# A change to a kernel

A Trainium2 kernel in raw Bass. Each change is traced through the code before it is run; then its result is given, and at the end why.

## The inputs

From the reference program:

~~~python
D_MODEL = 1024
BATCH = 1
SEQ = 512
DEPTH = 1
D_MIX = D_MODEL
DN_WIDTH = D_MIX // 2
DN_HEAD_K = 128
DN_HEAD_V = 128
DN_HEADS = DN_WIDTH // DN_HEAD_V
CONV_WIDTH = 4
CHUNK = 64
DF_WIDTH = D_MIX - DN_WIDTH
DF_HEAD_QK = 64
DF_HEAD_V = 2 * DF_HEAD_QK
DF_HEADS = DF_WIDTH // DF_HEAD_V
Q_BLOCK = 128
EPS = 1e-6
DN_QK = DN_HEADS * DN_HEAD_K
DN_V = DN_HEADS * DN_HEAD_V
DF_QK = DF_HEADS * 2 * DF_HEAD_QK
DF_V = DF_HEADS * DF_HEAD_V
COL_SIZES = (DN_QK, DN_QK, DN_V, DN_V, DN_HEADS, DN_HEADS, DF_QK, DF_QK, DF_V, DF_V)
IN_COLS = sum(COL_SIZES)
COL_OFFSETS = tuple(int(o) for o in np.cumsum(COL_SIZES)[:-1])
N_META = 16
D_FF = 2816
RET_HEADS = 4
RET_DK = 256
RET_DV = 512
RET_CHUNK = 128
ATT_HEADS = 8
ATT_DH = 128
IDX_HEADS = 8
IDX_DH = 64
TOPK_MAX = 256
DSA_QBLOCK = 32
ROPE_THETA = 10000.0
RET_QK = RET_HEADS * RET_DK
RET_V = RET_HEADS * RET_DV
ATT_W = ATT_HEADS * ATT_DH
IDX_Q = IDX_HEADS * IDX_DH
D_IN = sum(IN_SPLITS)
_drawn_inputs = setup_inputs
def setup_inputs(seed=0):
    out = dict(first_inputs(seed))
    for name, value in second_inputs(seed + 1).items():
        if name != "x":
            out[name + "_2"] = value
    return out
def setup_inputs(seed=0):
    import zlib
    import numpy as np
    out = dict(_drawn_inputs(seed))
    spreads = {}
    factors = {'q_gain': 2.765,
     'k_gain': 3.041,
     'lambda_q1': 8.0,
     'lambda_k1': 8.0,
     'lambda_k2': 21.64,
     'df_out_gain': 2.93,
     'ffn1_norm_2': 5.893,
     'mix_norm_2': 4.23,
     'ffn2_norm_2': 7.811,
     'final_norm_2': 8.269,
     'lambda_q2': 3.98}
    for name, (base, spread) in spreads.items():
        noise = np.random.default_rng([zlib.crc32(name.encode()), seed]).standard_normal(out[name].shape)
        drawn = base * np.exp(spread * noise) if base else spread * noise
        out[name] = __import__('jax').numpy.asarray(drawn.astype(out[name].dtype))
    for name, factor in factors.items():
        out[name] = (out[name] * factor).astype(out[name].dtype)
    return out
~~~

## The kernel

This version passes the check below. Parts that the changes do not touch are left out, as marked.

~~~python
from contextlib import ExitStack
import numpy as np
import concourse.bass as bass
from concourse import mybir
F32 = mybir.dt.float32
F32R = mybir.dt.float32r
ALU = mybir.AluOpType
ACT = mybir.ActivationFunctionType
AX = mybir.AxisListType
P = 128
D = 1024
KD = D // P
# ... lines 13 to 29 left out
RET_H = 4
# ... lines 31 to 41 left out
SQUARES_BEFORE_LAST = 1 + 3 * KD + RET_H * 8
SQUARES_BEFORE = [1, 1 + KD, 1 + 2 * KD + RET_H * 8]
# ... lines 44 to 47 left out
def results():
    r = []
    add = lambda key, blocks=0: r.append((key, blocks))
# ... lines 51 to 137 left out
    for hd in range(RET_H):
# ... lines 139 to 148 left out
        if hd + 1 < RET_H:
# ... lines 150 to 153 left out
        if hd + 1 < RET_H:
            add(("rn", hd))
    add(("gr", 0), 1)
    add(("rn", RET_H - 1))
    for j in range(1, GR_EARLY):
        add(("gr", j), 1)
    for j in range(KD):
        add(("wr", RET_H - 1, j), j % 2)
    for j in range(GR_EARLY, KD):
        add(("gr", j), 1)
    for j in range(KD):
        add(("mx", j), 1)
    ffn_results(add, 2)
    add(("norm", 5))
    return r
def ffn_jobs():
    jobs = []
    for p in range(1, KF // 2):
        jobs.append(("gate", p))
        if p % ROUND == 0:
            jobs += [("down", p // ROUND - 1, d) for d in range(KD // 2)]
        jobs.append(("up", p))
    return jobs
ROUND = 4
ROUNDS = KF // 2 // ROUND
REST = KF - 2 * ROUND * ROUNDS
JOBS = ffn_jobs()
MIX = 3
MIX_JOBS = [("rq", hd) for hd in range(1, RET_H)] + [("rg", hd, p) for hd in range(RET_H) for p in range(2)]
# ... lines 183 to 188 stand in the diff
RAWS = ["A11", "A12", "A22"]
SUMS = ["S1", "S2", "S3", "S4"]
BANKS = ["pa", "pe", "pb", "pc"]
FFN_RS = {1: 1, 2: 1}
SEEDS = ["P1", "P5", "P6", "P7"]
TOKEN_SUMS = ["T2", "T1", "T4", "T3"]
F_PARTS = ["B11", "B2", "T"]
PARTS_OF_FFN = len(F_PARTS) * ROUND * ROUNDS + REST
def f_part(i, pair, part):
    at = (i - 1) * PARTS_OF_FFN
    if pair < ROUND * ROUNDS:
        return at + len(F_PARTS) * pair + F_PARTS.index(part) + 1
    return at + len(F_PARTS) * ROUND * ROUNDS + 2 * (pair - ROUND * ROUNDS) + part + 1
def f_sum(i, pair):
    return (i - 1) * ROUND * ROUNDS + pair + 1
def job_at(i, n):
    return JOB_START[i] + n
def kept_at(job):
    return 2 * MIX_JOBS.index(job)
def product_at(i, n, name):
    return len(PRODUCTS) * job_at(i, n) + PRODUCTS.index(name) + 1
def operand_at(i, n, name):
    return len(OPERANDS) * job_at(i, n) + OPERANDS.index(name) + 1
def raw_low_at(i, n, name):
    return len(RAWS) * job_at(i, n) + RAWS.index(name) + 1
def sum_at(i, n, name):
    return len(SUMS) * job_at(i, n) + SUMS.index(name) + 1
def seed_at(i, n, name):
    return len(SEEDS) * job_at(i, n) + SEEDS.index(name) + 1
# ... lines 218 to 312 left out
    pair, r = divmod(s, PAIR_STEPS)
    return pair, r % 2, r // 2
def att_head(s):
    pair, j, _ = att_step(s)
# ... lines 317 to 338 left out
def fill_places():
    units, complete = {}, {}
    for g in range(ATT_H // 2):
        todo = projection_units(g + 1)
        cost, places, before = sum(u[3] for u in todo), PAIR_STEPS, 0
        for u in todo:
# ... lines 345 to 347 left out
            if u[0][0] != "ao" and (u is todo[-1] or todo[todo.index(u) + 1][0] != u[0]):
# ... lines 349 to 355 left out
TURNED = {k: i + 1 for i, k in enumerate(ROTATED)}
# ... lines 357 to 359 left out
for _key, _ in RESULTS:
# ... lines 361 to 366 left out
    elif _key in [("ho", i) for i in LATE_HEADS]:
        _p = (6 + LATE_HEADS.index(_key[1]), 1)
# ... lines 369 to 376 left out
    elif _key[0] in BANKS:
        _p = (BANKS.index(_key[0]) + (2 * (_key[2] % 2) if _key[0] in ("pb", "pc") else 0), 1)
# ... lines 379 to 412 left out
    elif _key[0] == "rn" and _key[1] + 1 < RET_H:
# ... lines 414 to 453 left out
def operand_place(i, n, name):
    o = (len(OPERANDS) * n + OPERANDS.index(name)) % (2 * RING)
# ... lines 456 to 485 left out
def rotations():
    pos = np.arange(TT, dtype=np.float32)
    def table(d, copies, signed):
        inv = np.float32(ROPE_THETA) ** (-np.arange(0, d, 2, dtype=np.float32) / np.float32(d))
        angle = (pos[:, None] * inv[None, :].astype(np.float32)).astype(np.float32).T
        cos, sin = np.cos(angle), np.sin(angle)
        cos = np.concatenate([cos] * copies)
        sin = np.concatenate([sin * (-1 if signed and k % 2 == 0 else 1) for k in range(copies)])
        return [cos, sin]
    t = table(128, 2, True) + table(64, 4, True) + table(256, 1, False)
    return np.ascontiguousarray(np.stack(t).transpose(1, 0, 2).astype(np.float32))
def retention_decay():
    out = np.zeros((P, RET_H, TT), np.float64)
    k, q = np.arange(P)[:, None], np.arange(TT)[None, :]
    for hd in range(RET_H):
# ... lines 501 to 513 left out
        self.engine, self.sem, self.count, self.last = engine, sem, 0, None
    def own(self, ins):
        self.count += 1
        ins.then_inc(self.sem, 1)
        self.last = (self.sem, self.count)
    def sig(self, ins, sem, value):
        ins.then_inc(sem, 1)
        self.last = (sem, value)
    def sync(self):
        self.engine.wait_ge(*self.last)
def build(nc, w_dram, x_dram, meta_dram, const_dram, small_dram, rot_dram, dec_dram, out_dram):
    with ExitStack() as ctx:
        def sb(name, shape, dt=F32, scope=ctx):
            return scope.enter_context(nc.sbuf_tensor(name, shape, dt))
        def sem(name):
            return ctx.enter_context(nc.semaphore(name))
# ... lines 530 to 555 left out
        with ExitStack() as scope:
# ... lines 557 to 559 left out
            t2_raw = sb("mix_sums", [P, KD // 2, 4, T // 2], F32, scope)
# ... lines 561 to 604 left out
        with ExitStack() as mix:
# ... lines 606 to 643 left out
            rqk_hi = mb("rqk_hi", [P, 4, TT], F32R)
            rqk_lo = mb("rqk_lo", [P, 4, TT], F32R)
# ... lines 646 to 725 left out
        s_gate = sem("gate_used")
        s_sigm = sem("att_gate_made")
        s_dec = sem("decay_loaded")
        s_rst = sem("ret_score_decayed")
        s_rsthi = sem("ret_score_hi_made")
        s_rstlo = sem("ret_score_lo_made")
        s_rqkhi = sem("ret_rotated_hi_made")
        s_rqklo = sem("ret_rotated_lo_made")
        s_rvhi = sem("ret_values_hi_made")
        s_y = sem("y_made")
        s_gained = sem("final_gain_in")
        s_rotd = sem("ret_rotated")
        s_rtt = sem("ret_rotation_loaded")
        s_out = sem("out_stored")
        s_hout = sem("h_stored")
        s_hback = sem("h_loaded")
        s_yaout = sem("att_out_stored")
        s_yaback = sem("att_out_loaded")
        s_kept = [sem(f"job_outputs_stored{i}") for i in range(2)]
        s_rql = sem("ret_queries_loaded")
        s_rgl = [sem(f"ret_gates_loaded{i}") for i in range(2)]
        s_rgs = sem("ret_gate_silu_made")
        s_t2raw = sem("mix_x_joined")
        s_t2sum = sem("mix_sums_made")
        s_t2hi = sem("mix_sums_hi_made")
        s_t2lo = sem("mix_sums_lo_made")
        rvm = const[:, CAUSAL:N_KEPT]
        kept_dram = nc.dram_tensor("kept", (P, 2 * len(MIX_JOBS), T), F32, kind="Internal").ap()
        h_dram = nc.dram_tensor("h_kept", (P, KD, T), F32, kind="Internal").ap()
        ya_dram = nc.dram_tensor("ya_kept", (P, KD, T), F32, kind="Internal").ap()
        def ret_scores(buffer, kt):
            at = sum(RET_WIDTHS[:kt])
            return buffer[:, at:at + RET_WIDTHS[kt]]
        residual_squares = [square[0][:], rs[0][:]]
        rs0, squares0 = dsz[:, 0, :], [dqk[:, k, :] for k in range(KD)]
        def out_made(a, k):
            return OUT_MADE[a] + sum(k1 <= k for _, k1 in OUT_PARTS[a])
        def halves(ap):
            return ap.rearrange("p (a c) -> p a c", a=2)
        def weight_part(i, n, name):
            if name in SUMS:
                return slot(("wx" if name == "S3" else "wy", i))[:, 0:512]
            b = FFN_FIRST[i] + 2 * n + (name[1] == "2")
            return w_raw[b % RING][:, (name[2] == "2") * 512:(name[2] == "2") * 512 + 512]
        def wait_kept(eng, n):
            eng.wait_ge(s_kept[n % 2], 16 * (n // 2 + 1))
        def staged(n):
# ... lines 773 to 775 left out
        def wait_f(eng, i, p, j):
# ... lines 777 to 779 left out
            n = JOBS.index(("up", p))
# ... lines 781 to 807 left out
        dnv = lambda name, n: n * len(DNV) + DNV.index(name) + 2
        block = ctx.enter_context(nc.Block())
        @block.sync
        def _(sp):
# ... lines 812 to 837 left out
            for a, (c0, c1) in enumerate(LAST_COLS):
# ... lines 839 to 842 left out
        def _(act):
# ... lines 844 to 903 left out
            def operand_high(i, n, name):
                j, cols = operand_place(i, n, name)
                o = len(OPERANDS) * n + OPERANDS.index(name)
# ... lines 907 to 1240 left out
            def rotate(key, half, w, heads=None):
                i = rot[0]
                wait_result(act, key)
                if i >= 2:
                    act.wait_ge(s_turned, i - 1)
                else:
                    act.wait_ge(s_sqd, made["sq"] - KD)
                for p in heads or range(0, P, 2 * half):
                    for a, b in ((p, p + half), (p + half, p)):
                        if w == T:
                            ins = nc.scalar.activation(square[i % 2][a:a + half, 0:T], slot(key)[b:b + half, 0:T], ACT.Copy)
                        else:
                            ins = nc.scalar.activation(halves(square[i % 2][:])[a:a + half], ps_all(key)[b:b + half], ACT.Copy)
                        A.own(ins) if (p, a) != (P - 2 * half, P - half) else A.sig(ins, s_rot, i + 1)
                rot[0] += 1
            ahead(("ik",))
            rsqrt(("norm", 2), 1.0 / D, TT)
            rotate(("ik",), 32, T, (64,))
            for j in range(4):
                x_high(2, 2 * j, 0, x2_hi)
                ahead(("iq", j))
                rotate(("iq", j), 32, T)
# ... lines 1263 to 1268 left out
            def projected(key):
                name, g = key[0], key[1]
                if name in ("aq", "ak"):
                    rotate(key, 64, T if name == "aq" else TT)
# ... lines 1273 to 1338 left out
                ahead(("ao", j))
                if j:
                    att_out_away(j - 1)
            att_out_away(KD - 1)
            def sigmoid(j):
                if j - 2 >= GR_EARLY:
                    act.wait_ge(s_gate, j - 1)
                copy_out(("gr", j), gates_kept[:, j, :] if j < GR_EARLY else square[j % 2][:, 0:T], ACT.Sigmoid)
            def keys_out(hd, j):
                copy_out(("rk", hd, j), rk_raw[:, j, :], w=TT)
            def rotated_high(hd, a):
                act.wait_ge(s_rotd, 2 * hd + a + 1)
                w = (T, TT)[a]
                for c in range(2):
                    A.sig(nc.scalar.activation(rqk_hi[:, 2 * a + c, 0:w], xt[c][:, 0:w], ACT.Copy), s_rqkhi, 4 * hd + 2 * a + c + 1)
            def values_out(hd):
                for i in range(2):
                    wait_result(act, ("rv", hd, i))
                    A.sig(nc.scalar.activation(rv[:, 2 * i:2 * i + 2, :].rearrange("p a c -> p (a c)"),
                                               slot(("rv", hd, i))[:, :], ACT.Copy), s_rvhi, 2 * hd + i + 1)
                A.sig(nc.scalar.activation(rvm[0:M, :], slot(("rv", hd, 2))[32:32 + M, 0:T], ACT.Copy), s_rvm, hd + 1)
            def mix_sum_high(pair):
                act.wait_ge(s_t2sum, pair + 1)
                nc.scalar.activation(t2_hi[:, pair], t2_raw[:, pair], ACT.Copy).then_inc(s_t2hi, 1)
            def mixer_jobs():
# ... lines 1364 to 1380 stand in the diff
                values_out(0)
                operand_high(i, 0, "A22")
                turn(i, 1)
                for n in range(len(MIX_JOBS)):
# ... lines 1385 to 1390 stand in the diff
                    if nxt:
                        operand_high(i, n + 1, "S1")
                    if n:
                        wait_evac(act, ("pb", i, n - 1))
                    copy_on(spare[:, 0:half], "pe", i, n, "P5")
                    if nxt:
                        operand_high(i, n + 1, "S2")
                    for taken in FREE["pc", i, n]:
                        wait_evac(act, taken)
                    copy_on(slot(("pc", i, n))[:, 0:half], "pb", i, n, "P6")
                    if nxt:
                        operand_high(i, n + 1, "A12")
                        operand_high(i, n + 1, "S3")
                    if n:
                        wait_evac(act, ("pe", i, n - 1))
                    copy_on(spare[:, HALF:HALF + half], "pc", i, n, "P7")
                    if nxt:
                        operand_high(i, n + 1, "S4")
                        operand_high(i, n + 1, "A22")
                    if n + 2 < len(MIX_JOBS):
                        turn(i, n + 2)
                made["w"], made["stop"] = FFN_FIRST[i] + FFN_BLOCKS[i], FFN_FIRST[2]
                w_split(made["w"] + RING - 1)
            def gates_in(hd):
                for p, buffer in enumerate((rg_early, rg_late)):
                    at = kept_at(("rg", hd, p))
                    wait_kept(act, at // 2)
                    act.dma_start(buffer[:], kept_dram[:, at:at + 2, :]).then_inc(s_rgl[p], 16)
            def queries_in(hd):
                at = kept_at(("rq", hd))
                wait_kept(act, at // 2)
                for j in range(2):
                    act.dma_start(square[j][:, 0:T], kept_dram[:, at + j, :]).then_inc(s_rql, 16)
            act.dma_start(rt_rot[:], rot_dram[:, 4:6]).then_inc(s_rtt, 16)
# ... lines 1425 to 1430 stand in the diff
                    w_split(BLOCK["rv", hd, 2] + RING + 1)
                    values_out(hd)
                    w_split(BLOCK["rv", hd, 2] + RING + 3)
                for kt in range(NQ):
                    act.wait_ge(s_rst, 5 * hd + kt + 1)
                    A.sig(nc.scalar.activation(ret_scores(rst_hi, kt), xt[kt % 2][:, 0:RET_WIDTHS[kt]], ACT.Copy),
                          s_rsthi, NQ * hd + kt + 1)
                act.wait_ge(s_rst, 5 * hd + 5)
                act.wait_ge(s_last, hd + 1)
                A.sig(nc.scalar.activation(rvm_parts[32:32 + M, :], rvm[0:M, :], ACT.Copy), s_rvmhi, 2 * hd + 1)
# ... lines 1441 to 1454 stand in the diff
                    for n in range(len(MIX_JOBS) - 2, len(MIX_JOBS)):
# ... lines 1456 to 1461 stand in the diff
                    nc.scalar.activation(buffer[:], buffer[:], ACT.Silu).then_inc(s_rgs, 1)
                if hd + 1 == RET_H:
                    for k in range(0, KD, 2):
                        act.dma_start(h[:, k:k + 2, TQ], h_dram[:, k:k + 2, :]).then_inc(s_hback, 16)
# ... lines 1466 to 1471 stand in the diff
            act.dma_start(ya_early[:], ya_dram[:, 0:GATES_KEPT, :]).then_inc(s_yaback, 16)
            act.dma_start(ya_late[:, 0:KD - GATES_KEPT, :], ya_dram[:, GATES_KEPT:KD, :]).then_inc(s_yaback, 16)
            made["table"] = None
            for j in range(1, GR_EARLY):
                ahead(("gr", j))
                sigmoid(j)
            for j in range(KD):
                ahead(("wr", RET_H - 1, j))
            for j in range(GR_EARLY, KD):
                ahead(("gr", j))
                if j == GR_EARLY:
                    x_high(2, 0, M, merged_hi)
                sigmoid(j)
                x_high(1, j - 1, M, merged_hi)
            x_high(1, KD - 1, M, merged_hi)
            for j in range(KD):
                ahead(("mx", j))
                if j:
                    x_high(1, j - 1, M)
# ... lines 1491 to 1499 left out
            for a, (c0, c1) in enumerate(LAST_COLS):
# ... lines 1501 to 1512 left out
        def _(dve):
            V = Own(dve, s_v)
            made = {"rs": 0, "x": 0, "acc": 0}
            def split(makers, c0=0, k0=0, hi=x_hi, lo=x_lo, ks=None):
                d0 = c0 if hi is x_hi else 0
                ks = ks or range(k0, k0 + len(makers))
                def low(m, k):
                    dve.wait_ge(s_xhi, m + 1)
                    V.sig(nc.vector.tensor_tensor(lo[:, k, d0:], xt[m % 2][:, c0:TT],
                                                  hi[:, k, d0:].bitcast(F32), ALU.subtract), s_xlo, m + 1)
                for i, maker in enumerate(makers):
# ... lines 1524 to 1550 left out
            for k in range(KD):
# ... lines 1552 to 1554 left out
                nc.vector.scalar_tensor_tensor(mixed_lo[:, k, :], h[:, k, TQ], sml("norm_gain", k), mixed_hi[:, k, :].bitcast(F32),
                                               ALU.mult, ALU.subtract).then_inc(s_ulo, 1)
# ... lines 1557 to 1570 left out
            def normed_low(k):
                dve.wait_ge(s_xhi, k + 1)
                V.sig(nc.vector.tensor_tensor(x_lo[:, k, M:TT], xt[k % 2][:, M:TT], x_hi[:, k, M:TT].bitcast(F32), ALU.subtract),
# ... lines 1574 to 1590 left out
            for j in range(12):
                if j == 11:
                    b = BLOCK[("ab",)]
                    dve.wait_ge(s_lo, LO_PIECES * (whole(b) + 1))
                    for i, w in enumerate((w_hi, w_lo)):
# ... lines 1596 to 1727 left out
            for n in range(NQ):
                tok = slice(n * P, n * P + P)
                if n == 1:
                    V.sync()
                    wait_evac(dve, ("lam",))
                    V.own(nc.vector.scalar_tensor_tensor(lamt[:, 4:5], lamt[:, 2:3], LAMBDA_INIT, lamt[:, 3:4], ALU.add, ALU.subtract))
# ... lines 1734 to 1737 left out
                V.own(nc.vector.tensor_tensor(DTt[:], heads(slot(("gcb", n))[:, 0:T]), per_token(sm[:, 0, n, :]), ALU.subtract))
# ... lines 1739 to 1764 left out
                for l in range(5):
# ... lines 1766 to 1774 left out
                    V.sig(nc.vector.tensor_tensor(U[:], U[:], heads(slot(("dU", n, l))[:, 0:T]), ALU.subtract), *evac_at(("dU", n, l)))
# ... lines 1776 to 1791 left out
                for c in range(2):
# ... lines 1793 to 1795 left out
                    if i:
                        wait_result(dve, ("wS", n, c))
                        V.sig(nc.vector.tensor_tensor(vnew[rr], u[rr], heads(slot(("wS", n, c))[rr, 0:T]), ALU.subtract), *evac_at(("wS", n, c)))
# ... lines 1799 to 1836 left out
            def x_low(j, c0):
                m = made["x"] - 1
                dve.wait_ge(s_xhi, m + 1)
                V.sig(nc.vector.tensor_tensor(x_lo[:, j, c0:TT], xt[m % 2][:, c0:TT], x_hi[:, j, c0:TT].bitcast(F32), ALU.subtract), s_xlo, m + 1)
            def x_sums(i, pair, c0):
                b11, b12, b21, b22 = (ts_raw[:, pair, t, 0:(TT - c0) // 2] for t in range(4))
                dve.wait_ge(s_tcopy, (i - 1) * KD + 2 * pair + 2)
                V.own(nc.vector.tensor_tensor(b22, b22, b12, ALU.subtract))
                V.own(nc.vector.tensor_tensor(b12, b12, b11, ALU.subtract))
                V.sync()
                V.own(nc.vector.tensor_tensor(b11, b22, b11, ALU.add))
                V.sync()
                V.sig(nc.vector.tensor_tensor(b21, b21, b11, ALU.subtract), s_tsum, (i - 1) * KD // 2 + pair + 1)
            def x_sums_low(i, pair, c0):
                half, at = (TT - c0) // 2, (i - 1) * KD // 2 + pair + 1
                dve.wait_ge(s_thi, at)
                V.sig(nc.vector.tensor_tensor(ts_lo[:, pair, :, 0:half], ts_raw[:, pair, :, 0:half],
                                              ts_hi[:, pair, :, 0:half].bitcast(F32), ALU.subtract), s_tlo, at)
# ... lines 1855 to 1889 left out
            def sum_low(i, n, name):
                j, cols = operand_place(i, n, name)
                dve.wait_ge(s_ohi, operand_at(i, n, name))
                V.sig(nc.vector.tensor_tensor(w_lo[j][:, cols], weight_part(i, n, name), w_hi[j][:, cols].bitcast(F32), ALU.subtract),
# ... lines 1894 to 1903 left out
            def second_sums(i, n):
                sum_low(i, n, "S1")
                weight_sum(i, n, "S2", weight_part(i, n, "S1"), weight_part(i, n, "A11"), ALU.subtract)
                weight_sum(i, n, "S3", weight_part(i, n, "A11"), slot(("wx", i))[:, 0:512], ALU.subtract)
            def third_sum(i, n):
                sum_low(i, n, "S2")
                weight_sum(i, n, "S4", weight_part(i, n, "A12"), weight_part(i, n, "S2"), ALU.subtract)
            def ffn(i, c0):
# ... lines 1912 to 1958 left out
                for n, job in enumerate(JOBS):
# ... lines 1960 to 1992 left out
                for j in range(2):
                    p, f = KF // 2 - 1, REST - 2 + j
                    dve.wait_ge(s_fhi, f_part(i, p, j))
                    V.sig(nc.vector.tensor_tensor(f_lo[:, f, 0:width], xt[j][:, 0:width], f_hi[:, f, 0:width].bitcast(F32), ALU.subtract),
# ... lines 1997 to 2025 left out
                for j in range(KD - 1 if i == 2 else KD):
                    down(("down", i, j), j, 0, w)
                    if i == 1:
# ... lines 2029 to 2031 left out
                        nc.vector.scalar_tensor_tensor(x_lo[:, j, :], h[:, j, :], sml("mix_gain", j), x_hi[:, j, :].bitcast(F32),
                                                       ALU.mult, ALU.subtract).then_inc(s_ulo, 1)
# ... lines 2034 to 2085 left out
            for j in range(5):
# ... lines 2087 to 2095 left out
                for k in ks:
                    dve.wait_ge(s_xhi, m0 + k + 1)
                    V.sig(nc.vector.tensor_tensor(x2_lo[:, k, :], xt[(m0 + k) % 2][:], x2_hi[:, k, :].bitcast(F32), ALU.subtract),
# ... lines 2099 to 2165 left out
            for s in range(ATT_STEPS + 3):
# ... lines 2167 to 2187 left out
                if s >= 3:
                    e = s - 3
                    n, key = att_step(e)[2], ("AV", e)
                    dve.wait_ge(s_athi, e + 1)
                    V.sig(nc.vector.tensor_tensor(att_lo[:, att_head(e), n * P:n * P + P], slot(key)[:, 0:P],
                                                  att_hi[:, att_head(e), n * P:n * P + P].bitcast(F32), ALU.subtract), *evac_at(key))
                for _ in range(TOP_WITHIN.get(s, 0)):
                    top([3])
                for key, _ in filled(s):
                    projected(key)
                for _ in range(TOP_BEHIND.get(s, 0)):
                    top([3])
                if s == ADMIT_STEP:
                    admit(3)
            dve.wait_ge(s_sigm, 1)
            for j in range(KD):
                key = ("ao", j)
                wait_result(dve, key)
                V.sig(nc.vector.tensor_tensor(ya[j], slot(key)[:, 0:T], ga[j], ALU.mult), *evac_at(key))
            V.own(nc.vector.memset(rstm_parts[:].bitcast(F32), 0.0))
            V.sig(nc.vector.memset(rvm_parts[:].bitcast(F32), 0.0), s_last, 1)
            for pair in range(KD // 2):
                both = slice(2 * pair, 2 * pair + 2)
# ... lines 2211 to 2217 stand in the diff
                else:
                    for j in range(2):
                        wait_evac(dve, (name, hd, j))
                x1, x2 = (square[j][:, 0:T] if name == "rq" else rk_raw[:, j, :] for j in range(2))
# ... lines 2222 to 2240 stand in the diff
                    dve.wait_ge(s_rvhi, 2 * hd + i + 1)
                    V.sig(nc.vector.tensor_tensor(rv_lo[:, part, :].rearrange("p a c -> p (a c)"), slot(key)[:, :],
                                                  rv[:, part, :].bitcast(F32).rearrange("p a c -> p (a c)"), ALU.subtract), *evac_at(key))
                dve.wait_ge(s_rvm, hd + 1)
                V.sig(nc.vector.tensor_tensor(rvm[0:M, :], slot(("rv", hd, 2))[0:M, 0:T], rvm[0:M, :], ALU.add), *evac_at(("rv", hd, 2)))
            def mix_sum_low(pair):
                dve.wait_ge(s_t2hi, pair + 1)
                nc.vector.tensor_tensor(t2_lo[:, pair], t2_raw[:, pair], t2_hi[:, pair].bitcast(F32), ALU.subtract).then_inc(s_t2lo, 1)
            def mixer_jobs():
                i, half, spare = MIX, T // 2, rs[(made["rs"] + 1) % 2]
                p5, u3 = spare[:, 0:half], spare[:, HALF:HALF + half]
                def last_quarter(n):
# ... lines 2253 to 2265 stand in the diff
                dve.wait_ge(s_hout, 16 * KD // 2)
                values_low(0)
                dve.wait_ge(s_yaout, 16 * KD)
                for n in range(len(MIX_JOBS)):
                    nxt = n + 1 < len(MIX_JOBS)
                    pa, pe, pb = ((bank, i, n) for bank in ("pa", "pe", "pb"))
                    if n:
                        last_quarter(n - 1)
                    V.sync()
                    if nxt:
                        first_sum(i, n + 1)
                        second_sums(i, n + 1)
                        third_sum(i, n + 1)
                    if n >= 2:
                        wait_kept(dve, n - 2)
                    dve.wait_ge(s_prod, product_at(i, n, "P2"))
                    V.sig(nc.vector.tensor_copy(staged(n)[:, 0, 0:half], slot(pa)[:, 0:half]), *evac_at(pa))
                    if nxt:
                        sum_low(i, n + 1, "S3")
                    dve.wait_ge(s_seed, seed_at(i, n, "P7"))
                    V.sig(nc.vector.tensor_tensor(staged(n)[:, 1, half:T], slot(pe)[:, 0:half], u3, ALU.add), *evac_at(pe))
                    if nxt:
                        sum_low(i, n + 1, "S4")
                    if n + 2 == len(MIX_JOBS):
                        V.sync()
                        for key in (("wx", i), ("wy", i)):
# ... lines 2292 to 2297 stand in the diff
                wait_result(dve, key)
                if hd == 0:
                    V.sig(nc.vector.tensor_copy(yr[:, j, :], slot(key)[:, 0:T]), *evac_at(key))
                else:
                    V.sig(nc.vector.tensor_tensor(yr[:, j, :], yr[:, j, :], slot(key)[:, 0:T], ALU.add), *evac_at(key))
            mixer_jobs()
            for hd in range(RET_H):
                if hd:
                    values_low(hd)
                    for j in range(WR_EARLY):
                        ret_out(hd - 1, j)
                dve.wait_ge(s_dec, 16 * (hd + 1))
                def score_low(kt):
                    dve.wait_ge(s_rsthi, NQ * hd + kt + 1)
                    V.sig(nc.vector.tensor_tensor(ret_scores(rst_lo, kt), xt[kt % 2][:, 0:RET_WIDTHS[kt]], ret_scores(rst_hi, kt).bitcast(F32),
                                                  ALU.subtract), s_rstlo, NQ * hd + kt + 1)
                V.sync()
                for kt in range(NQ + 1):
                    key = ("rs", hd, kt)
                    wait_result(dve, key)
                    w, d0 = T - max(kt * P - M, 0), (0 if kt else M)
                    if kt < NQ:
                        ins = nc.vector.tensor_tensor(xt[kt % 2][:, 0:w], slot(key)[:, 0:w], dec[:, d0:d0 + w], ALU.mult)
                    else:
                        ins = nc.vector.tensor_tensor(rstm[0:M, 0:w], slot(key)[0:M, 0:w], dec[0:M, 0:w], ALU.mult)
                    V.sig(ins, *evac_at(key))
                    V.sync()
                    dve.sem_inc(s_rst, 1)
                    if kt:
                        score_low(kt - 1)
                        V.sync()
                V.own(nc.vector.tensor_copy(rstm_parts[0:M, :], rstm[0:M, :]))
                V.own(nc.vector.tensor_copy(rstm_parts[64:64 + M, :], rstm[0:M, :]))
                V.sync()
                V.own(nc.vector.tensor_tensor(rstm_parts[32:32 + M, :], rstm[0:M, :], rstm_parts[0:M, :].bitcast(F32), ALU.subtract))
                dve.wait_ge(s_rvmhi, 2 * hd + 2)
                V.sig(nc.vector.tensor_tensor(rvm_parts[64:64 + M, :], rvm[0:M, :], rvm_parts[0:M, :].bitcast(F32), ALU.subtract),
                      s_last, hd + 2)
                if hd:
                    for j in range(WR_EARLY, KD):
# ... lines 2338 to 2344 stand in the diff
                    V.sync()
                    V.sig(nc.vector.tensor_tensor(square[0][:, 0:T], ret_y[:, d, :], ret_y[:, d, :], ALU.mult), s_acc, made["acc"] + 1)
# ... lines 2347 to 2352 stand in the diff
                        V.own(nc.vector.tensor_tensor(ret_y[:, 2 * p + j, :], ret_y[:, 2 * p + j, :], gates[:, j, :], ALU.mult))
                V.sync()
                def normed_out(d):
                    def maker(dst, m):
                        r = made["rs"]
                        if d == 0:
                            dve.wait_ge(s_rs, r + 1)
                        V.sig(nc.vector.tensor_tensor(dst, ret_y[:, d, :], rs[r % 2][:, 0:T], ALU.mult), s_xt, m + 1)
                    return maker
                split([normed_out(d) for d in range(4)], M, 0, y_hi, y_lo)
                V.sync()
                dve.sem_inc(s_rsd, 1)
                made["rs"] += 1
            for j in range(KD):
                ret_out(RET_H - 1, j)
            dve.wait_ge(s_yaback, 32)
            def merge(j):
                def maker(dst, m):
                    wait_evac(dve, ("gr", j))
# ... lines 2372 to 2383 left out
        def _(pe):
# ... lines 2385 to 2395 left out
            def sums(key, n, w, ones="ones"):
# ... lines 2397 to 2418 left out
            def dense(key, parts, x=(x_hi, x_lo), made_before=None, order=range(KD), made=s_xlo, halfway=None):
# ... lines 2420 to 2424 left out
                for i, k in enumerate(order):
# ... lines 2426 to 2446 left out
            for j in range(12):
                dense(("qkv", j), [(0, 0, T)], unscaled, made_before=0 if j == 0 else None, made=s_ulo,
                      halfway=norm_sum if j == 2 else None)
                for i in norms_after(j):
                    sums(("hn", i), 1, T)
# ... lines 2452 to 2463 left out
            for i in norms_after(12):
                sums(("hn", i), 1, T)
# ... lines 2466 to 2477 left out
            def aside():
# ... lines 2479 to 2500 left out
                for i in norm_at(p, 1):
                    sums(("hn", 8 + i), 1, T, "ones64")
                for i, first in HO_POINT.items():
                    if p == first + 1:
                        sums(("ho", i), 1, T)
# ... lines 2506 to 2534 left out
            for i, name in enumerate(("tri", "suffix")):
# ... lines 2536 to 2608 left out
            for j in range(4):
                out_part(j, 0, 1)
                if j % 2:
                    sums(("ho", LATE_HEADS[j // 2]), 1, T)
# ... lines 2613 to 2625 left out
            def product(i, n, name, half, source):
                operand = OPERANDS[PRODUCTS.index(name)]
# ... lines 2628 to 2642 left out
            def ffn(i, parts):
# ... lines 2644 to 2653 left out
                def f_and_x(n, job, name, k):
# ... lines 2655 to 2663 left out
                    return [a[:, k, TOKEN_SUMS.index(token_sum[name]), 0:half] for a in (ts_hi, ts_lo)]
                for n, job in enumerate(JOBS):
# ... lines 2666 to 2694 left out
                for a, (first, end) in enumerate(LAST_COLS):
# ... lines 2696 to 2859 left out
            def mix_tokens(n, name, k):
# ... lines 2861 to 2866 left out
                return [a[:, k, TOKEN_SUMS.index(token_sum[name]), :] for a in (t2_hi, t2_lo)]
# ... lines 2868 to 2872 left out
            for hd in range(RET_H):
# ... lines 2874 to 2877 left out
                pe.wait_ge(s_rqklo, 4 * hd + 4)
                for kt in range(NQ + 1):
# ... lines 2880 to 2883 left out
                    for d in range(2):
                        m = mm3(out, (rqk_hi[:, 2 + d, keys], rqk_lo[:, 2 + d, keys]), (rqk_hi[:, d, q0:T], rqk_lo[:, d, q0:T]), d == 0, d == 1)
# ... lines 2886 to 2889 left out
                if hd + 1 < RET_H:
# ... lines 2891 to 2906 left out
            total(("rn", RET_H - 1), 8, T)
            for j in range(1, GR_EARLY):
                dense(("gr", j), SEQ, (x2_hi, x2_lo))
            for j in range(KD):
                ret_out(RET_H - 1, j)
            xlo[0] += 4 * RET_H
# ... lines 2913 to 2919 left out
        def _(pool):
            def low(j, p, pieces=1):
                piece = slice(p * 1024 // LO_PIECES, (p + 1) * 1024 // LO_PIECES)
                nc.gpsimd.tensor_tensor(w_lo[j][:, piece], w_raw[j][:, piece], w_hi[j][:, piece].bitcast(F32),
                                        ALU.subtract).then_inc(s_lo, pieces)
            def raw_low(i, n, name):
                j, cols = operand_place(i, n, name)
                pool.wait_ge(s_ohi, operand_at(i, n, name))
                nc.gpsimd.tensor_tensor(w_lo[j][:, cols], weight_part(i, n, name), w_hi[j][:, cols].bitcast(F32),
                                        ALU.subtract).then_inc(s_rlo, 1)
            G = Own(pool, s_p)
            def f_sums(i, p, half):
                raw = fo_raw[:, p % ROUND, :, 0:half]
                b11, b12 = xt[0][:, 0:half], xt[0][:, half:2 * half]
                b21, b22 = xt[1][:, 0:half], xt[1][:, half:2 * half]
                wait_f(pool, i, p, 0)
                wait_f(pool, i, p, 1)
                G.own(nc.gpsimd.tensor_tensor(raw[:, 5], b22, b12, ALU.subtract))
                G.own(nc.gpsimd.tensor_tensor(raw[:, 3], b12, b11, ALU.subtract))
                G.sync()
                G.own(nc.gpsimd.tensor_tensor(raw[:, 4], raw[:, 5], b11, ALU.add))
                G.sync()
                G.sig(nc.gpsimd.tensor_tensor(raw[:, 6], b21, raw[:, 4], ALU.subtract), s_fsum, f_sum(i, p))
            def f_low(dst, src, high, at):
                pool.wait_ge(s_fhi, at)
                G.sig(nc.gpsimd.tensor_tensor(dst, src, high.bitcast(F32), ALU.subtract), s_flo, at)
# ... lines 2946 to 2955 left out
            def x_sums(i, pair, half):
                b11, b12, b21, b22 = (ts_raw[:, pair, t, 0:half] for t in range(4))
                pool.wait_ge(s_tcopy, (i - 1) * KD + 2 * pair + 2)
                G.own(nc.gpsimd.tensor_tensor(b22, b22, b12, ALU.subtract))
                G.own(nc.gpsimd.tensor_tensor(b12, b12, b11, ALU.subtract))
                G.sync()
                G.own(nc.gpsimd.tensor_tensor(b11, b22, b11, ALU.add))
                G.sync()
                G.sig(nc.gpsimd.tensor_tensor(b21, b21, b11, ALU.subtract), s_tsum, (i - 1) * KD // 2 + pair + 1)
# ... lines 2965 to 2974 left out
                    gate, up = before_job(n, "gate"), before_job(n, "up")
                    if nxt:
                        raw_low(i, n + 1, "A11")
                    if gate is not None:
                        for j in range(2):
                            pool.wait_ge(s_fsilu, (i - 1) * KF + 2 * gate + j + 1)
                            nc.gpsimd.tensor_tensor(square[j][:, 0:2 * half], square[j][:, 0:2 * half], rs[r % 2][:, 0:2 * half],
                                                    ALU.mult).then_inc(s_scaled, 1)
                    if up is not None and up < ROUND * ROUNDS:
                        f_sums(i, up, half)
                    if up is not None:
                        f_lows(i, up, half)
                    if nxt:
                        raw_low(i, n + 1, "A12")
                        raw_low(i, n + 1, "A22")
            def mix_sums(pair):
                b11, b12, b21, b22 = (t2_raw[:, pair, t, :] for t in range(4))
                pool.wait_ge(s_t2raw, pair + 1)
                G.own(nc.gpsimd.tensor_tensor(b22, b22, b12, ALU.subtract))
                G.own(nc.gpsimd.tensor_tensor(b12, b12, b11, ALU.subtract))
                G.sync()
                G.own(nc.gpsimd.tensor_tensor(b11, b22, b11, ALU.add))
# ... lines 2997 to 3003 stand in the diff
                        raw_low(MIX, n, name)
            pool.wait_ge(s_halfhi, 1)
            for p in range(LO_PIECES):
                if p == LO_PIECES // 2:
                    pool.wait_ge(s_hi, 1)
                low(0, p)
            for b in range(1, BLOCKS):
                i = ffn_of(b)
                if i is None:
                    pool.wait_ge(s_hi, whole(b) + 1)
                    if any(0 <= b - FFN_FIRST[f] - FFN_BLOCKS[f] < KD for f in (1, 2)):
                        pieces = -(-REST * LO_PIECES // KD)
                        for p in range(pieces):
                            low(b % RING, p, 1 if p < pieces - 1 else LO_PIECES - pieces + 1)
                        continue
                    for p in range(LO_PIECES):
                        low(b % RING, p)
                elif b == FFN_FIRST[MIX]:
                    mixer_jobs()
                elif b == FFN_FIRST[i]:
                    ffn(i, (0, M)[i - 1], FFN_RS[i])
def stream(inp):
# ... lines 3026 to 3099 left out
    for hd in range(RET_H):
# ... lines 3101 to 3103 left out
        if hd + 1 < RET_H:
# ... lines 3105 to 3107 left out
    ret_out(RET_H - 1)
# ... lines 3109 to 3159 left out
~~~

## The check

Each version is built for the chip and then run in the instruction-level simulator with its race detector on. The run must end, and the outputs must be finite and agree with the reference within bounds. A version can fail by a data race, a semaphore race, a deadlock, NaN or inf, wrong values, a read of memory that it has not written, or a refusal by the build. The simulator fills memory that was never written with NaN and refuses most reads of bytes that still belong to an earlier tile. The race detector takes semaphore waits and drains, with what follows from them, as order. Queue order serves between TensorE's matmuls and transposes, except in the row-tile case below; on another engine it does not order a compute instruction's write after an earlier compute instruction's read, whatever the distance. It also counts as data races, when nothing orders them, two engines on one PSUM bank and 32-partition quadrant, reads included; two matmuls from different row tiles of one tiling mode into one bank and quadrant; and two Pool instructions in which different Q7 cores both read or both write the same 16 partitions, the cores being counted from each operand's start partition. A wait on an engine's compute instruction covers its earlier compute instructions. Most reads of SBUF or PSUM bytes last written under another tensor's name are refused, padding included.

## Change 1, to the kernel above

~~~diff
--- before.py
+++ after.py
@@ -183,6 +183,9 @@
 JOBS_OF = {1: JOBS, MIX: MIX_JOBS, 2: JOBS}
 JOB_START = {1: 0, MIX: len(JOBS), 2: len(JOBS) + len(MIX_JOBS)}
 WR_EARLY = 2
+ROTATE_HIGH = (3, 6)
+ROTATION = ("products", "sums", "lows")
+SUMS_ON_VECTOR = 2
 GR_EARLY = 3
 PRODUCTS = ["P1", "P5", "P6", "P2", "P7", "P3", "P4"]
 OPERANDS = ["A11", "S1", "S2", "A12", "S3", "S4", "A22"]
@@ -1364,17 +1367,16 @@
                 i, half, spare = MIX, T // 2, rs[(made["rs"] + 1) % 2]
                 keys_out(0, 0)
                 w_split(BLOCK["rk", 0, 0] + RING)
-                rotated_high(0, 0)
+                mix_sum_high(0)
                 keys_out(0, 1)
                 w_split(FFN_FIRST[i] - 1)
                 turn(i, 0)
-                rotated_high(0, 1)
+                mix_sum_high(1)
                 operand_high(i, 0, "A11")
                 operand_high(i, 0, "S1")
-                mix_sum_high(0)
                 operand_high(i, 0, "S2")
                 operand_high(i, 0, "A12")
-                for pair in range(1, KD // 2):
+                for pair in range(2, KD // 2):
                     mix_sum_high(pair)
                 operand_high(i, 0, "S3")
                 operand_high(i, 0, "S4")
@@ -1385,6 +1387,8 @@
                     nxt = n + 1 < len(MIX_JOBS)
                     if nxt:
                         operand_high(i, n + 1, "A11")
+                    if n in ROTATE_HIGH:
+                        rotated_high(0, ROTATE_HIGH.index(n))
                     for taken in FREE["pb", i, n]:
                         wait_evac(act, taken)
                     copy_on(slot(("pb", i, n))[:, 0:half], "pa", i, n, "P1")
@@ -1425,6 +1429,7 @@
             act.dma_start(dec[:], dec_dram[:, 0]).then_inc(s_dec, 16)
             act.wait_ge(s_yaout, 16 * KD)
             mixer_jobs()
+            queries_in(1)
             gates_in(0)
             for hd in range(RET_H):
                 if hd:
@@ -1441,14 +1446,12 @@
                 A.sig(nc.scalar.activation(rvm_parts[0:M, :], rvm[0:M, :], ACT.Copy), s_rvmhi, 2 * hd + 2)
                 if hd + 1 < RET_H:
                     act.dma_start(dec[:], dec_dram[:, hd + 1]).then_inc(s_dec, 16)
-                    queries_in(hd + 1)
                     ahead(("rk", hd + 1, 0))
                     keys_out(hd + 1, 0)
                     ahead(("rk", hd + 1, 1))
                     keys_out(hd + 1, 1)
                     w_split(BLOCK["rk", hd + 1, 1] + RING)
-                    for a in range(2):
-                        rotated_high(hd + 1, a)
+                    rotated_high(hd + 1, 0)
                 else:
                     ahead(("gr", 0))
                 if hd == 0:
@@ -1456,6 +1459,8 @@
                         wait_kept(act, n)
                 for d in range(4):
                     copy_out(("ry", hd, d), ret_y[:, d, :])
+                if hd + 1 < RET_H:
+                    rotated_high(hd + 1, 1)
                 made["table"] = None
                 for p, buffer in enumerate((rg_early, rg_late)):
                     act.wait_ge(s_rgl[p], 16 * (hd + 1))
@@ -1466,6 +1471,8 @@
                     sigmoid(0)
                     ahead(("gr", 1))
                 rsqrt(("rn", hd), 1.0 / T, T)
+                if hd + 2 < RET_H:
+                    queries_in(hd + 2)
                 x_high(4, 0, M, y_hi)
                 if hd + 1 < RET_H:
                     gates_in(hd + 1)
@@ -2211,7 +2218,7 @@
                 nc.vector.tensor_tensor(t2_raw[:, pair].rearrange("p (j a) c -> p j (a c)", j=2), x2_hi[:, both, TQ].bitcast(F32),
                                         x2_lo[:, both, TQ].bitcast(F32), ALU.add).then_inc(s_t2raw, 1)
             dve.wait_ge(s_rtt, 16)
-            def rotate(hd, a):
+            def rotate(hd, a, steps=ROTATION):
                 name, w = (("rq", T), ("rk", TT))[a]
                 if name == "rq" and hd:
                     dve.wait_ge(s_rql, 32 * hd)
@@ -2222,19 +2229,31 @@
                 o1, o2 = xt[0][:, 0:w], xt[1][:, 0:w]
                 cos, sin = rt_rot[:, 0, TT - w:TT], rt_rot[:, 1, TT - w:TT]
                 V.sync()
-                V.own(nc.vector.tensor_tensor(o1, x1, cos, ALU.mult))
-                V.own(nc.vector.tensor_tensor(o2, x2, cos, ALU.mult))
-                V.own(nc.vector.tensor_tensor(x2, x2, sin, ALU.mult))
-                V.own(nc.vector.tensor_tensor(x1, x1, sin, ALU.mult))
-                V.sync()
-                V.own(nc.vector.tensor_tensor(o1, o1, x2, ALU.subtract))
-                V.sig(nc.vector.tensor_tensor(o2, o2, x1, ALU.add), s_rotd, 2 * hd + a + 1)
-                V.sync()
-                for c, o in enumerate((o1, o2)):
-                    n = 4 * hd + 2 * a + c + 1
-                    dve.wait_ge(s_rqkhi, n)
-                    V.sig(nc.vector.tensor_tensor(rqk_lo[:, 2 * a + c, 0:w], o, rqk_hi[:, 2 * a + c, 0:w].bitcast(F32), ALU.subtract),
-                          s_rqklo, n)
+                if "products" in steps:
+                    V.own(nc.vector.tensor_tensor(o1, x1, cos, ALU.mult))
+                    V.own(nc.vector.tensor_tensor(o2, x2, cos, ALU.mult))
+                    V.own(nc.vector.tensor_tensor(x2, x2, sin, ALU.mult))
+                    V.own(nc.vector.tensor_tensor(x1, x1, sin, ALU.mult))
+                    V.sync()
+                if "sums" in steps:
+                    V.own(nc.vector.tensor_tensor(o1, o1, x2, ALU.subtract))
+                    V.sig(nc.vector.tensor_tensor(o2, o2, x1, ALU.add), s_rotd, 2 * hd + a + 1)
+                    V.sync()
+                if "lows" in steps:
+                    for c, o in enumerate((o1, o2)):
+                        n = 4 * hd + 2 * a + c + 1
+                        dve.wait_ge(s_rqkhi, n)
+                        V.sig(nc.vector.tensor_tensor(rqk_lo[:, 2 * a + c, 0:w], o, rqk_hi[:, 2 * a + c, 0:w].bitcast(F32), ALU.subtract),
+                              s_rqklo, n)
+            def mix_sums(pair):
+                b11, b12, b21, b22 = (t2_raw[:, pair, t, :] for t in range(4))
+                V.sync()
+                V.own(nc.vector.tensor_tensor(b22, b22, b12, ALU.subtract))
+                V.own(nc.vector.tensor_tensor(b12, b12, b11, ALU.subtract))
+                V.sync()
+                V.own(nc.vector.tensor_tensor(b11, b22, b11, ALU.add))
+                V.sync()
+                V.sig(nc.vector.tensor_tensor(b21, b21, b11, ALU.subtract), s_t2sum, pair + 1)
             def values_low(hd):
                 for i in range(2):
                     key, part = ("rv", hd, i), slice(2 * i, 2 * i + 2)
@@ -2253,13 +2272,15 @@
                     pc = ("pc", i, n)
                     dve.wait_ge(s_prod, product_at(i, n, "P4"))
                     V.sig(nc.vector.tensor_copy(staged(n)[:, 1, 0:half], slot(pc)[:, 0:half]), *evac_at(pc))
-                rotate(0, 0)
-                rotate(0, 1)
+                dve.wait_ge(s_t2raw, KD // 2)
+                for pair in range(SUMS_ON_VECTOR):
+                    mix_sums(pair)
+                mix_sum_low(0)
                 first_sum(i, 0)
                 second_sums(i, 0)
-                mix_sum_low(0)
+                mix_sum_low(1)
                 third_sum(i, 0)
-                for pair in range(1, KD // 2):
+                for pair in range(SUMS_ON_VECTOR, KD // 2):
                     mix_sum_low(pair)
                 sum_low(i, 0, "S3")
                 sum_low(i, 0, "S4")
@@ -2292,6 +2313,8 @@
                             dve.sem_inc(evac_at(key)[0], 1)
                     dve.wait_ge(s_prod, product_at(i, n, "P3"))
                     V.sig(nc.vector.tensor_tensor(staged(n)[:, 0, half:T], slot(pb)[:, 0:half], p5, ALU.add), *evac_at(pb))
+                    if 1 <= n <= 6:
+                        rotate(0, (n - 1) // 3, ROTATION[(n - 1) % 3])
                 last_quarter(len(MIX_JOBS) - 1)
             def ret_out(hd, j):
                 key = ("wr", hd, j)
@@ -2338,7 +2361,7 @@
                         ret_out(hd - 1, j)
                 if hd + 1 < RET_H:
                     rotate(hd + 1, 0)
-                    rotate(hd + 1, 1)
+                    rotate(hd + 1, 1, ROTATION[:2])
                 V.own(nc.vector.memset(square[1][:, 0:T], 0.0))
                 for d in range(4):
                     wait_evac(dve, ("ry", hd, d))
@@ -2347,6 +2370,8 @@
                     V.sync()
                     V.sig(nc.vector.tensor_tensor(square[1][:, 0:T], square[1][:, 0:T], square[0][:, 0:T], ALU.add), s_acc, made["acc"] + 2)
                     made["acc"] += 2
+                if hd + 1 < RET_H:
+                    rotate(hd + 1, 1, ROTATION[2:])
                 for p, gates in enumerate((rg_early, rg_late)):
                     dve.wait_ge(s_rgs, 2 * hd + p + 1)
                     for j in range(2):
@@ -2997,7 +3022,7 @@
                 G.sync()
                 G.sig(nc.gpsimd.tensor_tensor(b21, b21, b11, ALU.subtract), s_t2sum, pair + 1)
             def mixer_jobs():
-                for pair in range(KD // 2):
+                for pair in range(SUMS_ON_VECTOR, KD // 2):
                     mix_sums(pair)
                 for n in range(len(MIX_JOBS)):
                     for name in RAWS:
~~~

### Trace

1. Hunks in order.
- New constants: `ROTATE_HIGH = (3, 6)`, the three `ROTATION` step names, `SUMS_ON_VECTOR = 2`.
- ScalarE job prologue: `rotated_high(0, 0)` and `(0, 1)` are replaced by `mix_sum_high(0)` and `mix_sum_high(1)`. The later loop starts at pair 2.
- ScalarE job loop: `rotated_high(0, 0)` at n=3, `(0, 1)` at n=6 (`xt`, `rqk_hi`, `s_rotd`, `s_rqkhi`).
- `queries_in(1)` goes right after `mixer_jobs()`. The per-head call becomes `queries_in(hd + 2)` after `rsqrt(("rn", hd))` (`square`, `s_rql`).
- `rotated_high(hd + 1, 1)` moves behind the four `ry` copies.
- VectorE `rotate` is cut into products, sums and lows. A VectorE `mix_sums` is added (`t2_raw`, `s_t2sum`).
- VectorE prologue: sums for pairs 0 and 1. Job loop: one rotation step for n=1..6.
- VectorE head loop: the lows of `rotate(hd + 1, 1)` come behind the squares.
- Pool: `mix_sums` now covers pairs 2 and 3 only.

2. Rotation of head 0. With `(n - 1) // 3`, n=1,2,3 give a=0 products, sums, lows; n=4,5,6 give a=1. ScalarE at n=3 waits `s_rotd` >= 1, which VectorE raises at the end of job 2. VectorE at the end of job 3 waits `s_rqkhi` >= 2, which ScalarE raises at the start of its job 3. At n=6, `s_rotd` >= 2 comes from job 5 and `s_rqkhi` 4 precedes the job-6 lows. No cycle among the printed waits. Products of a=1 overwrite `xt` in job 4, after the `s_rqkhi` wait, and `V.sync()` covers the earlier lows. `staged(n)` is left out, so its overlap with `square` or `xt` cannot be judged.

3. Does `queries_in(1)` overwrite head 0's queries while they are needed? ScalarE passed `act.wait_ge(s_rotd, 1)` at n=3. That increment sits on the last VectorE sum reading `x1`, and completion covers the preceding sum reading `x2`. The DMA is issued later from ScalarE, so it is ordered. `kept_at(("rq", 1))` is 0, so the DRAM source waits for store 0 at 16 on `s_kept[0]`. That closes it.

4. For hd=0, `queries_in(2)` follows `rsqrt(("rn", 0), ...)`. The rn result follows `s_acc`, after the last VectorE uses of `square[0]` and `square[1]`, and the rsqrt likely waits for that result. The body of `rsqrt` is omitted. `s_rql` goes 32, 64, 96; VectorE waited 32 in `rotate(1, 0)` before the squares that lead to rn. At hd=2, `hd + 2` is not below 4, and head 3 was requested at hd=1. The counts agree.

5. Split `rotate(hd + 1, 1)`. Sums leave results in `xt`; the square loop touches `square` and `ret_y`, not `xt`. ScalarE copies four `ry` results, then waits `s_rotd` >= 2*(hd+1)+2, already issued by VectorE before the `ry` waits. VectorE's lows then wait on highs that follow the copies. The order is acyclic; `normed_out` overwrites `xt` only after the lows and a `V.sync()`.

6. Now `s_t2sum`. Before the change Pool alone raised it: pairs 0,1,2,3 gave 1,2,3,4. Afterwards VectorE has:
`V.sig(... b21 ..., s_t2sum, pair + 1)` for pairs 0,1, and Pool has
`G.sig(... b21 ..., s_t2sum, pair + 1)` for pairs 2,3. Each is `then_inc(sem, 1)`; the value is only bookkeeping. Is anything holding Pool's pair 2 behind VectorE's pair 1?

7. VectorE starts after `dve.wait_ge(s_t2raw, KD // 2)`, that is 4. Pool's pair 2 waits `s_t2raw` >= 3, a count that does not involve VectorE's sums. No wait on `s_t2sum` or `s_v` stands in Pool's `mixer_jobs` before the loop.

8. Could Pool's weight blocks give the order indirectly? Pool enters `mixer_jobs` at `b == FFN_FIRST[MIX]`, after `pool.wait_ge(s_hi, whole(b) + 1)` for the block before. ScalarE may supply that high part in `w_split(FFN_FIRST[i] - 1)`, which comes after `mix_sum_high(0)` waited `s_t2sum` >= 1. So pair 2 may stand behind pair 0. If the earlier `w_split(BLOCK["rk", 0, 0] + RING)` already reaches it, even that is absent; RING is not printed. In neither case does ScalarE wait for pair 1 before the split: `keys_out(0, 1)` needs TensorE's result for rk, not VectorE's second sums.

9. Run the values. VectorE finishes pair 0: count 1. Pool finishes pair 2 before VectorE's pair 1: count 2. ScalarE's `mix_sum_high(1)` waits `act.wait_ge(s_t2sum, 2)` and passes, then reads `t2_raw[:, 1]` while VectorE may still be writing b11 or b21 there. The wait of 2 can be met by {pair 0, pair 1} or {pair 0, pair 2}. The engines are independent processors, as the Trainium skill's architecture overview says, so no queue order joins these increments.

10. On VectorE, after pair 1, `V.last` is `(s_t2sum, 2)`. The final wait for 4 needs both VectorE increments.

11. Inside VectorE's `mix_sums`: b22 and b12 are updated, synced, b11, synced, b21. The initial x joins are covered by the `s_t2raw` wait. The operands are SBUF views with equal shapes, and pairs 2 and 3 are disjoint from pairs 0 and 1. The arithmetic is sound; only the shared counter is not.

12. Weighing: rotations and query loads close on printed waits, but for the omitted lines of `staged(n)` and the omitted body of `rsqrt`. The counter shared by unordered VectorE and Pool increments does not; the wait for 2 has two possible sets of increments whatever the actual timing. A data race on `t2_raw` would follow on some schedules, but the ambiguous wait is there on all of them. Omitted lines could rescue it by an unseen order of Pool after VectorE's pair 1. The forecast is a semaphore race on `s_t2sum`.

Verdict before the run: it fails with a semaphore race (chance of passing: 10 in 100).

### Result

The version failed with a semaphore race.

~~~text
SemaphoreRace: Pool (I-25226) increments semaphore 211:mix_sums_made from 2 to 3 and is not ordered after Activation (I-3375)'s wait for it >= 2, which can be met by DVE (I-8091) (incremented it to 2) and also by this update: on hardware the wait may pass after either.
~~~

## Trying a fix

Step 9 found this fault. Activation's wait is `mix_sum_high(1)`'s for `s_t2sum` >= 2. DVE's update to 2 is pair 1's `b21`, and Pool's from 2 to 3 is its pair 2. With one shared counter and these waits, Pool's increments must follow both of VectorE's. A wait just before Pool's `b21` supplies that and leaves its earlier differences free.

~~~diff
--- before.py
+++ after.py
@@ -3021,4 +3021,5 @@
                 G.own(nc.gpsimd.tensor_tensor(b11, b22, b11, ALU.add))
                 G.sync()
+                pool.wait_ge(s_t2sum, pair)
                 G.sig(nc.gpsimd.tensor_tensor(b21, b21, b11, ALU.subtract), s_t2sum, pair + 1)
             def mixer_jobs():
~~~

Pool's pair 2 now increments only after counts 1 and 2 from VectorE, and pair 3 only after Pool's own 3. Each count then has one meaning, for ScalarE's waits and for `V.sync()`. VectorE's first two sums need only `s_t2raw` and its own counts, so no cycle appears. The remaining risk is a fault hidden behind this one, in the moved rotations or query loads, whose buffers stand partly in omitted lines. Chance of passing: 83 in 100.

The patched version passed the check.

The run confirms that the added wait cures the fault; the patched version was not run on a chip. `pool.wait_ge(s_t2sum, pair)` puts both Pool increments behind both of VectorE's. It gives up an overlap: Pool's last sum for pair 2, and with it pair 3, can no longer run ahead of VectorE's pairs. The split of the sums and the moved rotations stay.

## Why change 1 failed

The deciding rule is that an increment which a wait for at least a count did not count, but which could meet it in place of one that it counted, is safe only when it is ordered after the wait or after the increments that the wait counted. It comes from how semaphore waits are checked. In the kernel before the change, Pool alone made all four sums in order, which protected the same wait.

A chip could be harmed: the architecture page of the Trainium skill says engines run in parallel and synchronize only through semaphores. With pair 2 counted early, ScalarE could read `t2_raw[:, 1]` before VectorE's sums are done. No chip run shows this.

The trace in hindsight. The forecast was right, and step 9 decided it. Its two sets, which step 12 repeats, are complete only if Pool's pair 2 stands behind VectorE's pair 0. Without that order, pairs 2 and 3 could also make 2, and pair 2 alone could meet the wait for 1. Step 8 left that order open, as it rests on left-out lines and an unprinted RING. Step 10's point that `V.last` is `(s_t2sum, 2)` after pair 1 holds. Steps 2 and 4 left `staged(n)` and the body of `rsqrt` open; the patched version keeps those parts, so the check found nothing there.

To carry over. When part of a loop moves to a second engine while both engines keep incrementing one counter, list for each wait every set of increments that could reach its value, and look for an order that excludes all but one.
